# A change to a kernel

A Trainium2 kernel in raw Bass. Each change is traced through the code before it is run; then its result is given, and at the end why.

## The inputs

From the reference program:

~~~python
D_MODEL = 1024
BATCH = 1
SEQ = 256
DEPTH = 4
CHUNK = 64
N_MIXERS = 3
N_LAYERS_A = (DEPTH + 2) // 3
N_LAYERS_B = (DEPTH + 1) // 3
N_LAYERS_C = DEPTH // 3
RMS_EPS = 1e-6
N_MOD = 6
D_FF = -(-8 * D_MODEL // (3 * 256)) * 256
M_D_INNER = 2 * D_MODEL
M_HEAD_DIM = 64
M_HEADS = M_D_INNER // M_HEAD_DIM
M_GROUPS = 8
M_D_STATE = 128
M_D_CONV = 4
M_CONV_DIM = M_D_INNER + 2 * M_GROUPS * M_D_STATE
M_D_IN_PROJ = M_D_INNER + M_CONV_DIM + M_HEADS
R_HEAD_DIM = 64
R_HEADS = D_MODEL // R_HEAD_DIM
R_DECAY_LORA = max(32, int(round(1.8 * D_MODEL ** 0.5 / 32)) * 32)
R_AAA_LORA = max(32, int(round(1.8 * D_MODEL ** 0.5 / 32)) * 32)
R_GATE_LORA = max(32, int(round(0.6 * D_MODEL ** 0.8 / 32)) * 32)
R_GN_EPS = 64e-5
F_HEAD_DIM = 64
F_HEADS = D_MODEL // F_HEAD_DIM
Q_BLOCK = 128
kernel_name = 'hybrid_ssd_rwkv7_fox_adaln_trunk'
~~~

The reference program's inputs, by name, type and shape:

~~~text
x: float32 [1, 256, 1024]
c: float32 [1, 1024]
ada_w: float32 [4, 1024, 6144]
ada_b: float32 [4, 6144]
norm1_w: float32 [4, 1024]
norm2_w: float32 [4, 1024]
ffn_w1: float32 [4, 1024, 2816]
ffn_w3: float32 [4, 1024, 2816]
ffn_w2: float32 [4, 2816, 1024]
m_in_w: float32 [2, 1024, 6176]
m_conv_w: float32 [2, 4, 4096]
m_conv_b: float32 [2, 4096]
m_dt_bias: float32 [2, 32]
m_A_log: float32 [2, 32]
m_D: float32 [2, 32]
m_norm_w: float32 [2, 2048]
m_out_w: float32 [2, 2048, 1024]
r_mix: float32 [1, 6, 1024]
r_w_rkv: float32 [1, 3, 1024, 1024]
r_w0: float32 [1, 1024]
r_w1: float32 [1, 1024, 64]
r_w2: float32 [1, 64, 1024]
r_a0: float32 [1, 1024]
r_a1: float32 [1, 1024, 64]
r_a2: float32 [1, 64, 1024]
r_g1: float32 [1, 1024, 160]
r_g2: float32 [1, 160, 1024]
r_k_k: float32 [1, 1024]
r_k_a: float32 [1, 1024]
r_r_k: float32 [1, 16, 64]
r_lnx_w: float32 [1, 1024]
r_lnx_b: float32 [1, 1024]
r_out_w: float32 [1, 1024, 1024]
f_qkvf_w: float32 [1, 1024, 3088]
f_fgate_b: float32 [1, 16]
f_q_norm_w: float32 [1, 64]
f_k_norm_w: float32 [1, 64]
f_out_w: float32 [1, 1024, 1024]
~~~

## The kernel

This version passes the check below. Parts that the changes do not touch are left out, as marked.

~~~python
from contextlib import ExitStack
import math
import numpy as np
import concourse.bass as bass
from concourse import mybir
ALU = mybir.AluOpType
ACT = mybir.ActivationFunctionType
AX = mybir.AxisListType
F32 = mybir.dt.float32
F32R = mybir.dt.float32r
P = 128
D = 1024
S = 256
DEPTH = 4
KD = D // P
TT = S // P
# ... lines 17 to 25 left out
R_H = 16
# ... lines 27 to 33 left out
UNIT = 1024
SLOT = 2 * UNIT
RING = 4
UNITS = 5
# ... lines 38 to 69 left out
def trunk(nc, t, out):
    with ExitStack() as ctx:
        def sb(name, shape):
            return ctx.enter_context(nc.sbuf_tensor(name, shape, F32))
        def sem(name):
            return ctx.enter_context(nc.semaphore(name))
# ... lines 76 to 93 left out
        after = sb("after", [P, P])
# ... lines 95 to 113 left out
        w_hi = ctx.enter_context(nc.sbuf_tensor("w_hi", [P, UNITS, UNIT], F32R))
        w_lo = ctx.enter_context(nc.sbuf_tensor("w_lo", [P, UNITS, UNIT], F32R))
# ... lines 116 to 144 left out
        x_rows = carve(2048, TT, D)
# ... lines 146 to 148 left out
        xd = carve(8192, TT, M_IN)
# ... lines 150 to 153 left out
        m_pieces = part("m_pieces", 18048, TT, 96)
# ... lines 155 to 159 left out
        dtv = carve(18560, 5, TT, M_H)
        fqk = carve(0, 2, KD, S)
        fv = carve(4096, TT, D)
# ... lines 163 to 166 left out
        fst = carve(14080, 4, 2, R_H)
        ffv = carve(14208, 5, TT, R_H)
        f_pieces = part("f_pieces", 16640, TT, 96)
# ... lines 170 to 174 left out
        NE = 2 * R_H
# ... lines 176 to 187 left out
        r_vt = hT[:, :, :].rearrange("p a b -> p (a b)").rearrange("p (t d) -> p t d", t=TT)
        r_bt = arena[:, 0:2048].rearrange("p (t d) -> p t d", t=TT)
        r_kt = arena[:, 4096:6144].rearrange("p (t d) -> p t d", t=TT)
# ... lines 191 to 238 left out
        def rows(w, n0, nn):
            return w[:, n0:n0 + nn].rearrange("(k p) n -> p k n", p=P)
# ... lines 241 to 245 left out
        def load_ada(l, i):
            m, k = divmod(i, 4)
            add(("ada", l, i), (slice(0, SLOT), t["ada_w"][l][256 * k:256 * k + 256, m * D:(m + 1) * D].rearrange(
                "(k p) n -> p k n", p=P), P, D))
        def load_cols(how, key, w, n0):
            how(key, (slice(0, SLOT), rows(w, n0, 256), P, 256))
        def load_down(how, key, w, i):
            how((*key, i), (slice(0, SLOT), w[256 * i:256 * i + 256, :].rearrange("(k p) n -> p k n", p=P), P, D))
# ... lines 254 to 270 left out
        for l in range(DEPTH):
# ... lines 272 to 283 left out
            elif l % 3 == 1:
                for i in range(2):
                    load_cols(add, ("rkv", 1, i), t["r_w_rkv"][0, 1], i * 256)
                add(("lora",), (slice(0, 512), rows(t["r_w1"][0], 0, LORA), P, LORA),
                    (slice(512, 1024), rows(t["r_a1"][0], 0, LORA), P, LORA),
                    (slice(1024, 2048), t["r_w2"][0], (0, 64), 0),
                    (slice(1024, 2048), t["r_a2"][0], (64, 128), 0))
                add(("g1",), (slice(0, 1280), rows(t["r_g1"][0], 0, LORA_G), P, LORA_G))
                for j, i in [(1, 2), (1, 3)] + [(j, i) for j in (0, 2) for i in range(4)]:
                    load_cols(add, ("rkv", j, i), t["r_w_rkv"][0, j], i * 256)
                add(("g2",), (slice(0, 1024), t["r_g2"][0, 0:128], (0, 128), 0),
                    (slice(1024, 2048), t["r_g2"][0, 128:160], (0, 32), 0))
# ... lines 296 to 324 left out
        mark = {}
# ... lines 326 to 330 left out
        def _(pe):
            jobs = {"act": 0, "dve": 0, "aux": 0}
            def open_bank(who):
                n = jobs[who]
                if n >= 2:
                    pe.wait_ge(act_free if who == "act" else dve_free, n - 1)
                return (psum_act if who == "act" else psum_dve)[n % 2]
            def close_bank(who, last):
                jobs[who] += 1
                last.then_inc(act_full if who == "act" else dve_full, 1)
                return jobs[who]
# ... lines 342 to 351 left out
            def close_two(who, first, second):
                jobs[who] += 2
                full = {"act": act_full, "dve": dve_full, "aux": aux_full}[who]
                first.then_inc(full, 1)
# ... lines 356 to 366 left out
            def note(name):
                mark[name] = (jobs["act"], jobs["dve"])
# ... lines 369 to 388 left out
            def mm3(o, l, r, start=True, stop=True):
                mm(o, l[0], r[0], start, False)
                mm(o, l[0], r[1], False, False)
                return mm(o, l[1], r[0], False, stop)
            count = {"which": 0, "unit": 0, "unit_used": 0, "down": 0}
            def next_unit():
                u = count["unit"]
                count["unit"] += 1
                pe.wait_ge(split_ready, u + 1)
                return w_hi[:, u % UNITS, :], w_lo[:, u % UNITS, :]
            def unit_read(last):
                count["unit_used"] += 1
                last.then_inc(unit_used, 1)
                unit_release.append((unit_used, count["unit_used"]))
            def bank_read(who):
                unit_release.append(({"act": act_full, "dve": dve_full}[who], jobs[who]))
            def down(key, nk, rhs, between, ready=None):
                d = count["down"]
                count["down"] += 1
                if d:
                    pe.wait_ge(acc_free, 4 * d)
                def place(f):
                    return psum_acc[f // 2][:, f % 2 * S:(f % 2 + 1) * S], slice(f * P, (f + 1) * P)
                for k in range(nk - 2):
                    if ready:
                        ready(k)
                    w = next_unit()
                    for f in range(KD):
                        o, fs = place(f)
                        start = k == 0 and f % 2 == 0
                        last = mm3(o, (w[0][:, fs], w[1][:, fs]), rhs(k), start, False)
# ... lines 420 to 424 left out
                w = [next_unit() for k in ends]
                unit_release.extend([(acc_full, 4 * d + 4)] * 2)
                for f in range(KD):
                    o, fs = place(f)
                    for k, stop in zip(range(2), (False, True)):
                        last = mm3(o, (w[k][0][:, fs], w[k][1][:, fs]), rhs(ends[k]), False, stop)
# ... lines 431 to 434 left out
            def h_parts(k, r=slice(0, S)):
                need = KD * (count.get("split norms", 0) - 1) + k + 1
                if need > count.get("h waited", 0):
                    pe.wait_ge(h_split, need)
                    count["h waited"] = need
                return h_hi2[count["which"]][:, k, r], h_lo[:, k, r]
            def two_tiles(who):
                b = open_bank(who)
                for u in range(2):
                    w = [v.rearrange("p (k c) -> p k c", k=KD) for v in next_unit()]
                    for k in range(KD):
                        last = mm3(b[:, u * S:(u + 1) * S], (w[0][:, k, :], w[1][:, k, :]), h_parts(k), k == 0, k == KD - 1)
                    if u == 0:
                        unit_read(last)
                close_bank(who, last)
                bank_read(who)
            def h_high(k):
                need = KD * (count["split norms"] - 1) + k + 1
                pe.wait_ge(h_hi_ready, need)
                return h_hi2[count["which"]][:, k, :]
            def first_tiles(who, narrow=False, more=None):
# ... lines 456 to 460 left out
                else:
                    if narrow:
                        bn = open_bank("act")
                    b, b2 = open_bank(who), open_bank(more) if more else None
                w = [[v.rearrange("p (k c) -> p k c", k=KD) for v in next_unit()] for u in range(2)]
# ... lines 466 to 474 left out
                if more:
                    w.append([v.rearrange("p (k c) -> p k c", k=KD) for v in next_unit()])
# ... lines 477 to 479 left out
                for k in range(KD):
                    low = h_parts(k)[1]
                    if narrow:
                        last = mm(bn[0:M_H, 0:S], wn_hi[:, k, :], low, False, k == KD - 1)
                        if k == KD - 1:
                            close_bank("act", last)
# ... lines 486 to 489 left out
                close_bank(who, last)
                bank_read(who)
                if more:
                    for k in range(KD):
                        last = mm(b2[:, 0:S], w[2][0][:, k, :], h_parts(k)[1], False, k == KD - 1)
                    unit_read(last)
                    w = [v.rearrange("p (k c) -> p k c", k=KD) for v in next_unit()]
                    for k in range(KD):
                        last = mm3(b2[:, S:2 * S], (w[0][:, k, :], w[1][:, k, :]), h_parts(k), k == 0, k == KD - 1)
                    close_bank(more, last)
                    bank_read(more)
            def two_tiles_raw(key, who, src):
                n = arrive(pe, key)
                w = slot(n).rearrange("p (k c) -> p k c", k=KD)
                b = open_bank(who)
# ... lines 505 to 507 left out
                close_bank(who, last)
                freed(key, who)
            def narrow(part, copied, heads):
                read_out("act", copied)
                b = open_bank("act")
                for tt in range(TT):
                    last = mm(b[:, tt * heads:(tt + 1) * heads], part[0:heads, tt * P:(tt + 1) * P], ident[0:heads, 0:heads])
                close_bank("act", last)
            def reduce_part(l, m):
                pe.wait_ge(ada_used, ada_place[l, 4 * m + 3] + 1)
                v = part_sum(l, m)
                b = open_bank("dve")
                for k in range(KD):
                    last = mm(b[:, k:k + 1], v[:, k * P:(k + 1) * P], ones[:, 0:1])
                close_bank("dve", last)
            def part_as_rows(l, m):
                pe.wait_ge(ada_used, ada_place[l, 4 * m + 3] + 1)
                v = part_sum(l, m)
                b = open_bank("act")
                for j in range(4):
                    last = mm(b[32 * j:32 * j + 32, 0:S], ones[:, 0:32], v[:, j * S:(j + 1) * S])
                count["rows copied"] = close_bank("act", last)
            def rows_as_columns():
                read_out("act", count["rows copied"])
                b = open_bank("dve")
                for hf in range(2):
                    last = tr(b[:, hf * P:(hf + 1) * P], part_rows[:, hf * P:(hf + 1) * P])
                close_bank("dve", last)
# ... lines 536 to 540 left out
            def running_sums(a, heads, turn):
                pe.wait_ge(a_ready, turn)
                b = open_bank("dve")
                mm(b[:, 0:heads], after[:, :], a[:, 0, :])
                close_bank("dve", mm(b[:, heads:2 * heads], upto[:, 0:P], a[:, 1, :]))
            def sum_rows(pieces, turn):
                pe.wait_ge(pieces_ready, turn)
                b = open_bank("dve")
                for tt in range(TT):
                    last = tr(b[0:96, tt * P:(tt + 1) * P], pieces[:, tt, :].bitcast(F32))
                return close_bank("dve", last)
            norms = [0]
            def norm(l, which):
                bank = []
                def pair(j):
                    if not bank:
                        bank.append(open_bank("act"))
                    added = count["down"] and j < 2
                    if added:
                        pe.wait_ge(pair_added, 2 * (count["down"] - 1) + j + 1)
                    for k in (2 * j,) if added else (2 * j, 2 * j + 1):
                        if not added:
                            pe.wait_ge(nsq_ready, 5 * norms[0] + (j + 1 if j < 3 else k - 2))
                        last = mm(bank[0][:, 0:S], ones[:, :], nsq[:, k, :], k == 0, k == KD - 1)
                    if j < 3:
                        return
                    close_bank("act", last)
                    if l and which == 0:
                        reduce_part(l, 2)
                    if count["down"]:
                        keep_busy(5 if which else 8 if l == 1 else 2)
                    norms[0] += 1
                    count["which"] = which
                    if (l, which) == (1, 0):
                        all_read_out()
                    else:
                        count["split norms"] = count.get("split norms", 0) + 1
                return pair
            def x_out(j):
                pe.wait_ge(acc_free, 8 * DEPTH - 4 + j + 1)
                who = ("act", "dve")[j % 2]
                b = open_bank(who)
                for tt in range(TT):
                    for u in range(2):
                        last = tr(b[:, (2 * tt + u) * P:(2 * tt + u + 1) * P], x[:, 2 * j + u, tt * P:(tt + 1) * P])
                close_bank(who, last)
# ... lines 587 to 599 left out
            def mamba(o):
# ... lines 601 to 607 left out
                if count["down"]:
                    pe.wait_ge(acc_free, 4 * count["down"])
                place = {"step": 0}
                def weave(steps):
                    for at in range(place["step"], place["step"] + steps):
                        g, u, k = at // (2 * KD), at // KD % 2, at % KD
                        if k == 0:
                            place["w"] = [v.rearrange("p (k c) -> p k c", k=KD) for v in next_unit()]
                        w_h, w_l = place["w"]
                        last = mm3(psum_acc[g][:, u * S:(u + 1) * S], (w_h[:, k, :], w_l[:, k, :]), h_parts(k), k == 0, k == KD - 1)
# ... lines 618 to 625 left out
                def score(g):
                    b = open_bank("act")
                    mm(b[:, 0:256], xbcT[:, 16 + g, 0:P], xbcT[:, 24 + g, :])
                    close_bank("act", mm(b[:, 256:384], xbcT[:, 16 + g, P:S], xbcT[:, 24 + g, P:S]))
                for j in range(8):
                    b = open_bank("dve")
                    for tt in range(TT):
                        for u in range(2):
                            last = tr(b[:, (2 * tt + u) * P:(2 * tt + u + 1) * P], xbcT[:, 2 * j + u, tt * P:(tt + 1) * P])
                    close_bank("dve", last)
# ... lines 636 to 647 left out
                for h in range(M_H + 4):
                    if h < M_H:
# ... lines 650 to 652 left out
                        b = open_bank("act")
                        this = sel_r[0:96, h:h + 1].broadcast_to([96, P])
                        mm(b[:, 0:384], this, m_rows[0:96, :], True, False)
                        close_bank("act", mm(on_diagonals(b), neg_r[:, :], repeated(ident_r), False, True))
                        weave(1)
                    if h >= 4 and h % 2 == 0:
                        p = (h - 4) // 2
                        pe.wait_ge(gmat_ready, M_H * o + 2 * p + 2)
                        b = open_bank("dve")
                        for tt in range(TT):
                            for q in range(2):
                                hh, oo = 2 * p + q, slice(HD * q, HD * q + HD)
                                last = mm(b[oo, tt * P:256], xd[:, tt, hh * HD:(hh + 1) * HD], gm[:, hh % 4, 256 * tt:256 + 128 * tt], tt == 0, tt == 1)
                        close_bank("dve", last)
                note(("z", o))
                def square_sums(g):
                    pe.wait_ge(sq_ready, M_G * o + g + 1)
                    b = open_bank("act")
                    mm(b[:, 0:256], ones[:, :], sqz[:, 2 * g, :], True, False)
                    close_bank("act", mm(b[:, 0:256], ones[:, :], sqz[:, 2 * g + 1, :], False, True))
# ... lines 673 to 678 left out
                for i in range(WOVEN, BEFORE_SUMS):
                    two_tiles("act")
                    note(("zdone", o, i))
                for g in range(EARLY):
                    square_sums(g)
                for i in range(BEFORE_SUMS, M_G):
                    two_tiles("act")
                    note(("zdone", o, i))
                pe.wait_ge(woven_read, WOVEN * (o + 1))
                down(("mout", o), M_KT, lambda k: (y_hi[:, k, :], y_lo[:, k, :]), norm(3 * o, 1), normed)
            def fox():
                pe.wait_ge(wn_split, 2)
                note("fox")
                def head_sums(j):
                    pe.wait_ge(f_sq, j + 1)
                    b = open_bank("dve")
                    close_bank("dve", mm(b[:, :], halves[:, :], fsq[:, j % 2, :]))
                for i in range(8):
                    if i == 0:
                        copied = jobs["act"] + 1
                        first_tiles("act", narrow=True)
                    else:
                        two_tiles("act")
                    if i == 1:
                        narrow(f_narrow, copied, R_H)
                    if i == 6:
                        running_sums(ffv[:, 3], R_H, 2)
# ... lines 706 to 726 stand in the diff
                        for tt in range(TT):
                            last = tr(b[0:96, tt * P:(tt + 1) * P], f_pieces[:, tt, :].bitcast(F32))
                        rows_at = close_bank("act", last)
                note("foxhead")
                pe.wait_ge(f_qk, 8)
                pe.wait_ge(acc_free, 4 * count["down"])
                pe.wait_ge(aux_free, jobs["aux"])
                pe.wait_ge(selectors_ready, 3)
                read_out("act", rows_at)
                mark["foxaux"] = jobs["aux"]
                pair_out = {}
                def heads(p):
                    if p < R_H // 2:
                        if p >= 2:
                            pe.wait_ge(f_exp, 2 * p - 2)
                        b = [psum_acc[(mark["foxaux"] + 2 * p + q) % 4] for q in range(2)]
                        for q in range(2):
                            this = sel_r[0:96, 2 * p + q:2 * p + q + 1].broadcast_to([96, P])
                            mm(b[q][:, 0:384], this, f_rows[0:96, :], True, False)
                            mm(on_diagonals(b[q]), ident_r[:, :], repeated(neg_r), False, False)
                        last = [None, None]
                        for qs, cs, ks in ((slice(0, P), slice(0, P), slice(0, P)), (slice(P, S), slice(P, 384), slice(0, S))):
                            for q in range(2):
# ... lines 750 to 755 stand in the diff
                            pe.wait_ge(f_norm, hh + 1)
                            b = open_bank("act")
                            for c in range(3):
                                last = tr(b[:, c * P:(c + 1) * P], flg[:, hh % 6, c * P:(c + 1) * P])
                            close_bank("act", last)
                    if p >= 3:
                        read_out("act", mark["foxhead"][0] + 2 * (p - 3) + 2)
                        b = open_bank("dve")
                        for tt in range(TT):
                            for q in range(2):
                                hh, oo = 2 * (p - 3) + q, slice(HD * q, HD * q + HD)
                                last = mm(b[oo, tt * P:256], fv[:, tt, hh * HD:(hh + 1) * HD], fpT[:, hh % 4, 256 * tt:256 + P * tt], tt == 0, tt == 1)
                        pair_out[p - 3] = close_bank("dve", last)
                for p in range(R_H // 2 + 1):
                    heads(p)
                pe.wait_ge(f_exp, R_H)
                def ready(k):
                    if k in (1, 2):
                        heads(R_H // 2 + k)
                    read_out("dve", pair_out[k])
                down(("fout",), KD, lambda k: (o_hi[:, k, :], o_lo[:, k, :]), norm(2, 1), ready)
            def rwkv():
                note("rwkv")
                note("kproj")
                b, last = open_two("dve"), [None, None]
                w = [slot(arrive(pe, ("rkv", 1, i))).rearrange("p (k c) -> p k c", k=KD) for i in range(2)]
# ... lines 782 to 794 left out
                b = open_bank("act")
                for k in range(KD):
                    last = mm(b[0:64, 0:S], w1[:, k, :], r_xsA[:, k, :], k == 0, k == KD - 1)
                close_bank("act", last)
                pe.wait_ge(xs_ready, 2)
                b = open_bank("act")
                for k in range(KD):
                    last = mm(b[64:128, 0:S], a1[:, k, :], r_xsR[:, k, :], k == 0, k == KD - 1)
                close_bank("act", last)
                pe.wait_ge(xs_ready, 3)
                g1 = slot(arrive(pe, ("g1",)))[:, 0:1280].rearrange("p (k c) -> p k c", k=KD)
                b = open_bank("act")
# ... lines 807 to 810 left out
                close_bank("act", last)
                freed(("g1",), "act")
                read_out("act", mark["rwkv"][0] + 2)
                for j in range(4):
                    b, last = open_two("act"), [None, None]
                    for u in range(2):
                        c = (2 * j + u) * P
                        for m in range(2):
                            pr = slice(64 * m, 64 * m + 64)
# ... lines 820 to 822 left out
                    if u == 0:
                        w = slot(arrive(pe, key)).rearrange("p (k c) -> p k c", k=KD)
                        bk = open_bank("dve")
                    for k in range(KD):
                        last = mm(bk[:, u * S:(u + 1) * S], w[:, k, u * P:(u + 1) * P], r_xsB[:, k, :], k == 0, k == KD - 1)
                    if u:
                        close_bank("dve", last)
# ... lines 830 to 832 left out
                for i in range(4):
# ... lines 834 to 837 left out
                    for j in range(4):
                        pe.wait_ge(r_a2p, j + 1)
                        b = open_bank("dve")
                        close_bank("dve", mm(b[:, :], halves[:, :], arena[:, 4096 + NB * j:4096 + NB * (j + 1)]))
# ... lines 842 to 845 left out
                def turned(src):
                    for j in range(4):
                        b = open_bank("act")
                        for tt in range(TT):
                            for u in range(2):
                                last = tr(b[:, (2 * tt + u) * P:(2 * tt + u + 1) * P], src[:, 2 * j + u, tt * P:(tt + 1) * P])
                        close_bank("act", last)
# ... lines 853 to 855 left out
                def half(i):
                    return slice(64 * i, 64 * i + 64)
                def tokens(c):
                    return slice(c * CH, (c + 1) * CH)
                def gram(who, pair, lh, rh):
                    b, last = open_two(who), [None, None]
                    for e in range(8):
                        k, tt = 4 * pair + e // 2, e % 2
                        for q in range(2):
                            for par in range(2):
                                c = tokens(2 * tt + par)
# ... lines 867 to 877 left out
                def both(pair, lh):
                    n = jobs["aux"]
                    pe.wait_ge(aux_free, n)
                    for e in range(8):
                        k, tt = 4 * pair + e // 2, e % 2
                        for q in range(2):
                            b = psum_acc[(n + 2 * (e // 4) + q) % 4]
                            for par in range(2):
                                c = tokens(2 * tt + par)
# ... lines 887 to 893 left out
                pe.wait_ge(acc_free, 4 * count["down"])
                grown, N_read, P_read, X_read = {}, {}, {}, {}
                def product(lv, pair):
# ... lines 897 to 908 left out
                    for s in range(2):
                        b = open_bank("act")
# ... lines 911 to 913 left out
                        X_read[pair] = close_bank("act", last)
# ... lines 915 to 959 left out
                mark["solved"] = jobs["dve"]
                all_read_out()
                def chunk_round(banks, chunks, *terms):
                    last = [None, None]
                    for k in range(KD):
                        for n, (lh, rh) in enumerate(terms):
                            for s, c in enumerate(chunks):
                                tt, pr = c // 2, half(c % 2)
                                for q in range(2):
                                    h = 2 * k + q
                                    last[s] = mm(banks[s][half(q), k * HD:(k + 1) * HD], lh(pr, h, tt), rh(pr, h, tt),
                                                 n == 0, n == len(terms) - 1)
                    return last
                def by_head(v):
                    return lambda pr, h, tt: v[pr, tt, h * HD:(h + 1) * HD]
                def by_entry(v):
                    return lambda pr, h, tt: v[pr, 16 * (h // 8) + 8 * (h % 2) + 2 * (h % 8 // 2) + tt, :]
                G, H = by_entry(r_GH[:, :, 0, :]), by_entry(r_GH[:, :, 1, :])
                states = (by_head(r_bt), H), (by_head(r_kt), by_head(r_vt))
                first = jobs["aux"] + 1
# ... lines 980 to 990 left out
                pe.wait_ge(aux_free, first)
# ... lines 992 to 997 left out
                b = open_bank("dve")
                close_bank("dve", chunk_round((b,), (3,), (G, by_entry(r_Arb)))[0])
# ... lines 1000 to 1009 left out
                def gate_pair(j):
                    b = open_bank("act")
                    cc = [slice((2 * j + u) * P, (2 * j + u + 1) * P) for u in range(2)]
# ... lines 1013 to 1015 left out
                    mark["gate", j] = close_bank("act", last)
# ... lines 1017 to 1021 left out
                b = open_bank("dve")
                close_bank("dve", outer((b,), (3,))[0])
# ... lines 1024 to 1027 left out
                for j in range(4):
                    b = open_bank("dve")
                    close_bank("dve", mm(b[:, :], halves[:, :], arena[:, 12288 + NB * j:12288 + NB * (j + 1)]))
# ... lines 1031 to 1033 left out
                for j in range(4):
                    pe.wait_ge(r_a2p, 4 + j + 1)
                    b = open_bank("act")
                    close_bank("act", mm(b[:, :], halves[:, :], arena[:, NB * j:NB * (j + 1)]))
# ... lines 1038 to 1040 left out
            b = open_bank("act")
            close_bank("act", tr(b[:, 0:KD], vrow[0:KD, 0, :], KD))
# ... lines 1043 to 1045 left out
            for v in range(NVT):
                r = min(P, NVEC - v * P)
                b = open_bank("act")
                close_bank("act", tr(b[:, 0:r], vrow[0:r, v, :], r))
            pe.wait_ge(consts, 1)
            pe.wait_ge(x_landed, 16)
            for j in range(4):
                b = open_bank("act")
                for u in range(2):
                    for tt in range(TT):
                        last = tr(b[:, (2 * u + tt) * P:(2 * u + tt + 1) * P], x_rows[:, tt, (2 * j + u) * P:(2 * j + u + 1) * P])
                close_bank("act", last)
# ... lines 1058 to 1073 left out
        def _(dve):
# ... lines 1075 to 1082 left out
            def take():
                dve.wait_ge(dve_full, job[0] + 1)
                return psum_dve[job[0] % 2]
            def give(ins):
                job[0] += 1
                ins.then_inc(dve_free, 1)
                dve.wait_ge(dve_free, job[0])
# ... lines 1090 to 1124 left out
            at = {"load": 0, "unit": 0}
            keys = list(key_of)
            def stream(until):
                if not rwkv_done[0]:
                    until = min(until, before_rwkv)
                while at["load"] < len(loads):
                    n = at["load"]
                    if n in unit_of:
                        while at["unit"] < unit_of[n] + 2:
                            u = at["unit"]
                            if u >= until:
                                return
                            dve.wait_ge(hi_ready, u + 1)
                            raw = unit_view(n, u - unit_of[n])
                            o = w_lo[:, u % UNITS, :]
                            hi = w_hi[:, u % UNITS, :].bitcast(F32)
                            if len(raw.shape) == 3:
                                o, hi = (v.rearrange("p (k c) -> p k c", k=KD) for v in (o, hi))
                            tell(V.tensor_tensor(o, raw, hi, ALU.subtract), split_ready, hold=False)
                            at["unit"] += 1
                        release[n] = (split_ready, unit_of[n] + 2)
                    elif keys[n][0] == "ada":
                        if u_next(n) >= until:
                            return
                        adaln(*keys[n][1:])
                    at["load"] += 1
# ... lines 1151 to 1177 left out
            def sum_pieces(sums, rest, pieces, heads, signs, negated=None):
                b = take()
                for tt in range(TT):
                    tell(V.tensor_scalar(sums[:, tt, :], b[:, tt * heads:(tt + 1) * heads], signs[tt], None, ALU.mult))
# ... lines 1182 to 1228 left out
            def ffn(l):
                f0 = first_unit("up", l, 0, 0)
                def low(i):
                    v = slice(2 * i, 2 * i + 2)
                    dve.wait_ge(g_hi_ready, KF // 2 * l + i + 1)
                    tell(V.tensor_tensor(flat(g_lo[:, v, :]), gx[:, i % 3, :], flat(g_hi[:, v, :]).bitcast(F32), ALU.subtract), g_split, hold=False)
                stream(f0 + UNITS)
                for i in range(KF // 2):
                    stream(f0 + 4 * i + 2 + UNITS)
                    b = take()
                    dve.wait_ge(act_free, mark[("ffn", l)][0] + i + 1)
# ... lines 1240 to 1243 left out
                if l in (1, 2):
                    split_narrow(l + 1, R_H if l == 1 else M_H)
# ... lines 1246 to 1250 left out
            def mamba(o):
                f0 = first_unit("xbc", o, 0)
                stream(f0 + UNITS)
# ... lines 1254 to 1257 left out
                for j in range(16):
                    stream(f0 + 2 * j + UNITS)
# ... lines 1260 to 1276 left out
                tell(V.scalar_tensor_tensor(out=dtv[:, 4], in0=dtv[:, 3], scalar=-1.0,
                                            in1=rowb[:, 64 + o * 32:96 + o * 32].unsqueeze(1).broadcast_to([P, TT, M_H]),
                                            op0=ALU.mult, op1=ALU.mult), a_ready)
                for j in range(8):
                    b = take()
                    for tt in range(TT):
                        ins = V.tensor_tensor(xd[:, tt, 256 * j:256 * j + 256].rearrange("p (h d) -> p h d", h=4),
                                              b[:, tt * 256:(tt + 1) * 256].rearrange("p (h d) -> p h d", h=4),
                                              dtv[:, 3, tt, 4 * j:4 * j + 4].unsqueeze(2).broadcast_to([P, 4, HD]), ALU.mult)
                        give(ins) if tt else tell(ins)
# ... lines 1287 to 1290 left out
                    if j == 4:
                        stream(f0 + 36)
                    if j == 7:
                        stream(f0 + 37)
                a0 = mark[("head", o)][0]
# ... lines 1296 to 1299 left out
                for h in range(M_H):
# ... lines 1301 to 1304 left out
                    if h in REFILL:
                        stream(f0 + 32 + UNITS + 1 + REFILL.index(h))
                pair_out(14)
                pair_out(15)
                def gated(g):
                    stream(f0 + 32 + 2 * g + UNITS)
                    if g < WOVEN:
                        dve.wait_ge(woven_read, WOVEN * o + g + 1)
                    else:
                        dve.wait_ge(act_free, mark[("zdone", o, g)][0])
                    tell(V.tensor_tensor(flat(xbcT[:, 2 * g:2 * g + 2, :]), flat(xbcT[:, 2 * g:2 * g + 2, :]), zs[:, g % 2, :], ALU.mult), yz_ready)
                def normed(g):
# ... lines 1317 to 1321 left out
                    v = slice(2 * g, 2 * g + 2)
# ... lines 1323 to 1330 left out
                    normed(g - EARLY)
                    gated(g)
                stream(m0 + UNITS)
                for g in range(EARLY, M_G):
                    normed(g)
                    stream(m0 + UNITS + g - EARLY)
                for k, m in MIXER_REDUCED.items() if o == 0 else ():
                    stream(m0 + min(k + 1, M_KT - 3) + UNITS)
                    reduced_part(0, m)
                stream(m0 + M_KT + UNITS - 3)
            def fox():
                f0 = first_unit("qkv", 0)
                stream(f0 + UNITS)
                tell(V.memset(f_pieces[:, :, :].bitcast(F32), 0.0))
                def scaled(i):
                    dve.wait_ge(f_rs, i + 1)
                    m, j = i // 4, i % 4
                    v = flat(fqk[:, m, 2 * j:2 * j + 2, :])
                    tell(V.scalar_tensor_tensor(out=v, in0=v, scalar=qkw[:, m:m + 1], in1=frs[:, i % 2, :], op0=ALU.mult, op1=ALU.mult), f_qk)
                for i in range(8):
                    stream(f0 + 2 * i + 2 + UNITS)
                    if i == 4:
                        dve.wait_ge(dt_e, 2)
                        tell(V.scalar_tensor_tensor(out=ffv[:, 3], in0=ffv[:, 0], scalar=0.0, in1=ffv[:, 2], op0=ALU.min, op1=ALU.subtract), a_ready)
                    if i == 5:
                        sum_pieces(ffv[:, 0], ffv[:, 2], f_pieces, R_H, (1.0, -1.0))
                    b = take()
# ... lines 1358 to 1369 stand in the diff
                    if p < R_H // 2:
                        for h in (2 * p, 2 * p + 1):
                            dve.wait_ge(aux_full, x0 + h + 1)
                            for blk, r in enumerate(spans):
                                tell(V.tensor_reduce(fst[:, 1, blk, h:h + 1], psum_acc[(x0 + h) % 4][:, r], AX.X, ALU.max, negate=True),
                                     f_max if blk else dve_step)
                    if 1 <= p < R_H // 2 + 1:
                        h0 = 2 * p - 2
                        dve.wait_ge(f_exp, h0 + 2)
                        tell(V.reciprocal(fst[:, 3, :, h0:h0 + 2], fst[:, 2, :, h0:h0 + 2]))
                        for h in (h0, h0 + 1):
# ... lines 1381 to 1390 stand in the diff
                rs = r_hid[:, 2, :]
                tell(V.memset(rs, 1.0))
                tell(V.memset(rs.rearrange("p (c t) -> p c t", c=NC)[:, :, 0:1], 0.0))
                def mixed(mi, buf, k):
                    return V.scalar_tensor_tensor(out=buf[:, k, :], in0=r_dx[:, k, :], scalar=col("r_mix", mi * KD + k),
                                                  in1=hT[:, k, :], op0=ALU.mult, op1=ALU.add)
                def inputs(mi, buf):
                    for k in range(KD):
                        tell(mixed(mi, buf, k), xs_ready if k == KD - 1 else dve_step)
                def key_out(j):
                    b = take()
                    give(V.tensor_copy(flat(r_k[:, 2 * j:2 * j + 2, :]), b[:, :]))
                def key_scaled(j):
                    v = slice(2 * j, 2 * j + 2)
                    tell(V.tensor_tensor(r_xsA[:, v, :], r_k[:, v, :], wide("r_k_k", 2 * j, 2), ALU.mult), k_scaled)
                for k in range(KD):
                    dve.wait_ge(h_ready, k + 1)
                    tell(V.tensor_tensor(r_dx[:, k, 1:S], hT[:, k, 0:S - 1], hT[:, k, 1:S], ALU.subtract))
                    tell(V.tensor_scalar(r_dx[:, k, 0:1], hT[:, k, 0:1], -1.0, None, ALU.mult))
                    tell(mixed(1, r_xsB, k), xk_ready)
                inputs(3, r_xsA)
                inputs(4, r_xsR)
                inputs(5, r_xsV)
                key_out(0)
                key_out(1)
                dve.wait_ge(act_full, m0 + 2)
                inputs(0, r_xsR)
# ... lines 1418 to 1451 left out
                def unit(v, u):
# ... lines 1453 to 1457 left out
                def both(pair, near, near_mask, far):
                    for i in range(2):
                        for q in range(2):
                            b = take_aux()[:, :].rearrange("p (e a d) -> p e a d", e=4, a=2)
                            E = slice(8 * (2 * pair + q) + 4 * i, 8 * (2 * pair + q) + 4 * i + 4)
                            tell(V.tensor_tensor(near[:, E, :], b[:, :, 0, :], every(near_mask, 4), ALU.mult))
                            give_aux(V.tensor_tensor(far[:, E, :], b[:, :, 1, :], every(upto_c[:, :], 4), ALU.mult))
                def first_inverses(pair):
                    both(pair, r_Z, level[:, 0, :], r_Arb)
                    for u in (2 * pair, 2 * pair + 1):
                        tell(V.tensor_tensor(unit(r_Z, u), unit(r_Z, u), every(eye_c[:, :]), ALU.add), inverse_ready)
                def product(lv, pair):
                    for h in range(2):
                        b = take()
                        give(V.tensor_tensor(unit(r_P, 2 * pair + h), blocks(b), every(level[:, lv, :]), ALU.mult))
# ... lines 1473 to 1505 left out
                def shifted(c):
                    b = take()
                    cs = slice(c * CH, (c + 1) * CH)
# ... lines 1509 to 1519 left out
                for c in range(1, NC):
                    b = take()
                    cs = slice(c * CH, (c + 1) * CH)
                    dve.wait_ge(act_free, mark["chunks"][0] + 4 + c + 1)
# ... lines 1524 to 1530 left out
                def low(j):
                    v = slice(2 * j, 2 * j + 2)
                    dve.wait_ge(ry_hi_ready, j + 1)
                    tell(V.tensor_tensor(flat(ry_lo[:, v, :]), flat(r_k[:, v, :]), flat(ry_hi[:, v, :]).bitcast(F32), ALU.subtract), ry_split, hold=False)
                for j in range(4):
# ... lines 1536 to 1542 left out
                    dve.wait_ge(act_free, mark["gate", j])
# ... lines 1544 to 1573 left out
            for j in (1, 3):
                b = take()
                give(V.tensor_copy(x_rows[:, :, 2 * j * P:(2 * j + 2) * P], b[:, :].rearrange("p (t d) -> p t d", t=TT)))
                tell(V.memset(small[:, 2:3], 0.0), rows_dve)
        @block.scalar
        def _(act):
# ... lines 1580 to 1587 left out
            def take():
                act.wait_ge(act_full, job[0] + 1)
                return psum_act[job[0] % 2]
            def give(ins):
                job[0] += 1
                ins.then_inc(act_free, 1)
                act.wait_ge(act_free, job[0])
# ... lines 1595 to 1601 left out
            def stream(until):
                if not rwkv_done[0]:
                    until = min(until, before_rwkv)
                while at[0] < min(until, n_units[0]):
                    u = at[0]
                    n = split_loads[u // 2]
                    if u % 2 == 0:
                        act.wait_ge(landed[n % RING], arrive_at[n])
                    if u >= UNITS:
                        act.wait_ge(*unit_release[u - UNITS])
                    o = w_hi[:, u % UNITS, :]
                    raw = unit_view(n, u % 2)
                    if len(raw.shape) == 3:
                        o = o.rearrange("p (k c) -> p k c", k=KD)
                    tell(A(o, raw, ACT.Copy), hi_ready)
                    at[0] += 1
# ... lines 1618 to 1645 left out
            def ffn(l):
                f0 = first_unit("up", l, 0, 0)
                def high(i):
                    act.wait_ge(dve_free, mark[("ffn", l)][1] + i + 1)
                    tell(A(flat(g_hi[:, 2 * i:2 * i + 2, :]), gx[:, i % 3, :], ACT.Copy), g_hi_ready)
                for i in range(KF // 2):
                    stream(f0 + 4 * i + UNITS)
# ... lines 1653 to 1656 left out
                    stream(f0 + 4 * i + 2 + UNITS)
# ... lines 1658 to 1668 left out
            def log1p_exp(v, heads):
                b = take()
                give(A(v[:, 0], b[:, 0:TT * heads].rearrange("p (t h) -> p t h", t=TT), ACT.Copy))
# ... lines 1672 to 1674 left out
            def mamba(o):
                f0 = first_unit("xbc", o, 0)
                stream(f0 + UNITS)
# ... lines 1678 to 1686 left out
                d0 = mark[("conv", o)][1]
                def bank_of(j):
                    return d0 + j
# ... lines 1690 to 1700 left out
                for j in range(16):
                    stream(f0 + 2 * j + UNITS)
# ... lines 1703 to 1710 left out
                stream(f0 + 32 + UNITS)
# ... lines 1712 to 1717 left out
                for h in range(M_H):
# ... lines 1719 to 1725 left out
                    if h in REFILL:
                        stream(f0 + 32 + UNITS + 1 + REFILL.index(h))
                def gated(g):
                    stream(f0 + 32 + 2 * g + UNITS)
# ... lines 1730 to 1765 left out
                for k in MIXER_REDUCED if o == 0 else ():
                    stream(m0 + k + UNITS - 1)
                    rows_out()
                stream(m0 + M_KT + UNITS - 2)
            def fox():
                f0 = first_unit("qkv", 0)
                stream(f0 + UNITS)
                b = take()
                give(A(f_narrow[0:R_H, :], b[0:R_H, 0:S], ACT.Identity, bias=nbias[0:R_H, 2:3]))
                def project(i):
                    b = take()
                    m, j = i // 4, i % 4
                    tell(A(fsq[:, i % 2, :], b[:, :], ACT.Square), f_sq)
                    give(A(flat(fqk[:, m, 2 * j:2 * j + 2, :]), b[:, :], ACT.Copy))
                def inv_rms(i):
                    act.wait_ge(dve_free, mark["fox"][1] + i + 1 + (i >= 5))
                    tell(A(frs[:, i % 2, :], frs[:, i % 2, :], ACT.Ln, scale=1.0 / HD, bias=epsc[:, 0:1]))
                    tell(A(frs[:, i % 2, :], frs[:, i % 2, :], ACT.Exp, scale=-0.5), f_rs)
                for i in range(8):
                    stream(f0 + 2 * i + UNITS)
                    project(i)
                    if i == 1:
                        log1p_exp(ffv, R_H)
                    stream(f0 + 2 * i + 2 + UNITS)
                    if i:
                        inv_rms(i - 1)
                inv_rms(7)
# ... lines 1793 to 1800 stand in the diff
                        for h in (2 * p, 2 * p + 1):
                            act.wait_ge(f_max, h + 1)
                            b = psum_acc[(x0 + h) % 4]
                            tell(A(flg[:, h % 6, 0:P], b[:, 0:P], ACT.Exp, bias=fst[:, 1, 0, h:h + 1], accum_out=fst[:, 2, 0, h:h + 1]))
                            ins = A(flg[:, h % 6, P:384], b[:, P:384], ACT.Exp, bias=fst[:, 1, 1, h:h + 1], accum_out=fst[:, 2, 1, h:h + 1])
                            tell(ins, f_exp)
                    if p >= 2:
                        for h in (2 * p - 4, 2 * p - 3):
                            b = take()
# ... lines 1810 to 1815 stand in the diff
                give(A(r_hid[0:64, 0, :], b[0:64, 0:S], ACT.Tanh))
                b = take()
                give(A(r_hid[64:128, 0, :], b[64:128, 0:S], ACT.Copy))
                b = take()
                tell(A(r_hgS[:, 0, :], b[:, 0:S], ACT.Sigmoid))
                give(A(r_hgS[0:32, 1, :], b[0:32, S:2 * S], ACT.Sigmoid))
                for j in range(4):
                    for dst, w in ((r_s, "r_w0"), (r_a, "r_a0")):
                        b = take()
                        for u in range(2):
                            k = 2 * j + u
                            ins = A(dst[:, k, :], b[:, u * S:(u + 1) * S], ACT.Sigmoid, bias=col(w, k))
                            give(ins) if u else tell(ins)
                def features(dst, j):
                    b = take()
                    give(A(flat(dst[:, 2 * j:2 * j + 2, :]), b[:, :], ACT.Copy))
                def tokens(dst):
                    for j in range(4):
                        b = take()
                        give(A(dst[:, :, 256 * j:256 * j + 256], b[:, :].rearrange("p (t d) -> p t d", t=TT), ACT.Copy))
                log_exp_table()
                act.wait_ge(r_v2a, 1)
                tell(A(flat(r_s), flat(r_s), ACT.Exp, scale=-E_HALF), r_a2v)
                for j in range(4):
                    act.wait_ge(k_scaled, j + 1)
                    if j == 0:
                        act.wait_ge(dve_free, mark["kproj"][1] + 4)
# ... lines 1843 to 1845 left out
                for j in range(4):
                    act.wait_ge(dve_free, mark["ksum"][1] + j + 1)
# ... lines 1848 to 1871 left out
                def key_tokens():
                    for j in range(4):
                        b = take()
                        for q in range(2):
                            E = 16 * (j // 2) + 8 * q + 4 * (j % 2)
                            ins = A(r_KU[:, E:E + 4, 0, :].rearrange("p (k t) d -> p t k d", t=TT),
                                    b[:, :].rearrange("p (t k q d) -> p q t k d", t=TT, k=2, q=2)[:, q], ACT.Copy)
# ... lines 1879 to 1895 left out
                act.wait_ge(dve_full, mark["solved"])
# ... lines 1897 to 1909 left out
                for j in range(4):
                    act.wait_ge(dve_free, mark["gn"][1] + j + 1)
# ... lines 1912 to 1919 left out
                for j in range(4):
                    act.wait_ge(r_gated, j + 1)
                    v = slice(2 * j, 2 * j + 2)
# ... lines 1923 to 1940 left out
            for dst, src in (
                    (nbias[0:M_H, 0:2], t["m_dt_bias"].rearrange("a h -> h a")),
                    (nbias[0:R_H, 2:3], t["f_fgate_b"].rearrange("a h -> h a"))):
# ... lines 1944 to 1965 left out
            for j in (0, 2):
                b = take()
                give(A(x_rows[:, :, 2 * j * P:(2 * j + 2) * P], b[:, :].rearrange("p (t d) -> p t d", t=TT), ACT.Copy))
                tell(A(small[:, 0:1], epsc[:, 2:3], ACT.Copy), rows_act)
        @block.gpsimd
        def _(pool):
# ... lines 1972 to 2021 left out
            for l in range(1, DEPTH):
                pool.wait_ge(acc_free, 8 * l - 4)
                if l == 1:
                    pool.dma_start(wnar[:, :, 0:R_H], t["f_qkvf_w"][0][:, 3 * D:].rearrange("(k p) n -> p k n", p=P)).then_inc(wdt_landed, 16)
# ... lines 2026 to 2028 left out
        def _(sp):
# ... lines 2030 to 2041 left out
            for j in range(4):
                sp.wait_ge(rows_dve if j % 2 else rows_act, j // 2 + 1)
                cs = slice(2 * j * P, (2 * j + 2) * P)
# ... lines 2045 to 2065 left out
~~~

## The check

Each version is built for the chip and then run in the instruction-level simulator with its race detector on. The run must end, and the outputs must be finite and agree with the reference within bounds. A version can fail by a data race, a semaphore race, a deadlock, NaN or inf, wrong values, a read of memory that it has not written, or a refusal by the build. The simulator fills memory that was never written with NaN and refuses most reads of bytes that still belong to an earlier tile.

## Change 1, to the kernel above

~~~diff
--- before.py
+++ after.py
@@ -706,21 +706,27 @@
                     if i:
                         head_sums(i - 1)
                 head_sums(7)
-                for i in range(4):
-                    b = open_bank("dve")
-                    first = count["unit"] % UNITS
-                    for u in range(2):
-                        next_unit()
+                value_job = {}
+                def value_steps(n0, n1):
+                    if n0 == 0:
+                        value_job["bank"] = open_bank("dve")
+                        value_job["first"] = count["unit"] % UNITS
+                        for u in range(2):
+                            next_unit()
+                    b, first = value_job["bank"], value_job["first"]
                     def unit_pair(w, k):
                         at = w[:, first, k * P:(k + 1) * P]
                         return bass.AP(w, at.offset, [[UNITS * UNIT, P], [((first + 1) % UNITS - first) * UNIT, 2], [1, P]])
-                    for tt in range(TT):
-                        for k in range(KD):
-                            last = mm3(b[:, tt * 256:(tt + 1) * 256], h_parts(k, slice(tt * P, (tt + 1) * P)),
-                                       (unit_pair(w_hi, k), unit_pair(w_lo, k)), k == 0, k == KD - 1)
-                    close_bank("dve", last)
-                    bank_read("dve")
-                    bank_read("dve")
+                    for n in range(n0, n1):
+                        tt, k = n // KD, n % KD
+                        last = mm3(b[:, tt * 256:(tt + 1) * 256], h_parts(k, slice(tt * P, (tt + 1) * P)),
+                                   (unit_pair(w_hi, k), unit_pair(w_lo, k)), k == 0, k == KD - 1)
+                    if n1 == TT * KD:
+                        close_bank("dve", last)
+                        bank_read("dve")
+                        bank_read("dve")
+                for i in range(3):
+                    value_steps(0, TT * KD)
                     if i == 0:
                         pe.wait_ge(pieces_ready, 2)
                         b = open_bank("act")
@@ -750,6 +756,8 @@
                                 rr = slice(HD * q, HD * q + HD)
                                 last[q] = mm(b[q][:, cs], fqk[rr, 0, p, qs], fqk[rr, 1, p, ks], False, True)
                         close_two("aux", *last)
+                    if 1 <= p <= 3:
+                        value_steps(*((0, 8), (8, 11), (11, TT * KD))[p - 1])
                     if 2 <= p < R_H // 2 + 2:
                         for q in range(2):
                             hh = 2 * (p - 2) + q
@@ -1358,12 +1366,14 @@
                     give(V.tensor_copy(frs[:, i % 2, :], b[:, :]))
                     if i:
                         scaled(i - 1)
-                for i in range(4):
+                def values_out(i):
+                    b = take()
+                    give(V.tensor_copy(fv[:, :, 256 * i:256 * i + 256], b[:, :].rearrange("p (t d) -> p t d", t=TT)))
+                for i in range(3):
                     stream(f0 + 16 + 2 * i + UNITS)
                     if i == 0:
                         scaled(7)
-                    b = take()
-                    give(V.tensor_copy(fv[:, :, 256 * i:256 * i + 256], b[:, :].rearrange("p (t d) -> p t d", t=TT)))
+                    values_out(i)
                 x0 = mark["foxaux"]
                 spans = slice(0, P), slice(P, 384)
                 for p in range(R_H // 2 + 3):
@@ -1381,10 +1391,14 @@
                             for blk, r in enumerate(spans):
                                 tell(V.tensor_scalar(flg[:, h % 6, r], flg[:, h % 6, r], fst[:, 3, blk, h:h + 1], None, ALU.mult),
                                      f_norm if blk else dve_step)
+                    if p == 3:
+                        values_out(3)
                     if p >= 3:
                         b = take()
                         tell(V.tensor_copy(o_hi[:, p - 3, :], b[:, 0:256]))
                         give(V.tensor_tensor(o_lo[:, p - 3, :], b[:, 0:256], o_hi[:, p - 3, :].bitcast(F32), ALU.subtract))
+                    if p >= R_H // 2:
+                        stream(f0 + 30 + 2 * min(p - R_H // 2, 1))
                 stream(first_unit("fout", 0) + KD + UNITS - 3)
             def rwkv():
                 m0 = mark["rwkv"][0]
@@ -1793,8 +1807,8 @@
                 b = take()
                 tell(A(f_rows[0:96, P:384], b[0:96, 0:S], ACT.Copy))
                 give(A(f_rows[0:96, 0:P], b[0:96, 0:P], ACT.Copy))
-                stream(f0 + 24 + UNITS - 1)
-                d0 = mark["foxhead"][1]
+                stream(f0 + 20 + UNITS)
+                d0 = mark["foxhead"][1] + 1
                 x0 = mark["foxaux"]
                 for p in range(R_H // 2 + 2):
                     if p < R_H // 2:
@@ -1810,6 +1824,8 @@
                             if p >= 4:
                                 act.wait_ge(dve_full, d0 + p - 3)
                             give(A(fpT[:, h % 4, :], b[:, 0:384], ACT.Copy))
+                    if 4 <= p <= 6:
+                        stream(f0 + 25 + p)
                 stream(first_unit("fout", 0) + KD + UNITS - 2)
             def rwkv():
                 b = take()
~~~

### Trace

1. The hunks in order.
   - PE, values: the four-trip value loop becomes `value_steps(n0, n1)`, run whole for i = 0..2. It touches a `psum_dve` bank, `dve_full`, `dve_free`, `split_ready`, `unit_release`, `w_hi`/`w_lo` and the h parts.
   - PE, `heads(p)`: the fourth value tile is spread over p = 1, 2, 3 as steps 0-8, 8-11 and 11-16.
   - DVE, values: `values_out(i)` is split out and its loop stops at i = 2, so `stream` stops at f0+25 where it went to f0+27.
   - DVE, head loop: `values_out(3)` at p == 3, and `stream(f0 + 30 + 2 * min(...))` at p >= 8.
   - ACT, before the heads: `stream(f0 + 20 + UNITS)` replaces f0+28, and `d0` gains 1.
   - ACT, head loop: `stream(f0 + 25 + p)` at the end of trips 4, 5 and 6.

2. Does the split value tile keep its PSUM group intact? The group for tt=0 is steps 0..7 and ends in trip 1. Step 8 has k == 0 and clears the bank's written-bits, as the PSUM page of the Trainium skill states, but columns 0-255 have finished accumulating by then. Steps 8-10 run in trip 2, 11-15 in trip 3. Scores between them go to `psum_acc` and transposes to `psum_act`. The pair outputs open a dve bank only at p >= 3, below the closing call. No other job uses the open bank.

3. Operands and unit indices. `first` is stored before the two `next_unit()` calls at n0 == 0 and kept in `value_job`. For tile 3 it is (f0+22) % 5, and `unit_pair` forms the same view as before. The two `bank_read("dve")` calls append releases for f0+22 and f0+23 at p = 3. Nothing else in `heads` appends to `unit_release`, so the list stays in unit order.

4. Job counts on dve. `note("foxhead")` now records three value jobs, and the fourth closes before pair 0. DVE takes it by `values_out(3)` before its `take()` for pair 0 in trip 3, so both sides agree. ACT reuses `fpT` slots at p >= 4 with `act.wait_ge(dve_full, d0 + p - 3)`. At p = 4, pair 0 must be out: foxhead[1] + 1 (value) + 1 (pair 0) = d0 + 1. The added 1 is right.

5. Do units 22 and 23 arrive for tile 3? ACT streams to f0+25. Its last unit there, f0+24, waits for the release of f0+19, which is value tile 1 closing. That tile needs units 18 and 19, already split by DVE's `stream(f0+21)`. DVE's i = 2 call splits through f0+24. PE in trip 1 then finds 22 and 23, and its bank needs only value tile 1 copied. This part runs.

6. What may alias? `flg` is now written by ACT while PE still reads the h parts. The lines placing `flg`, `fpT` and h_lo are left out, so this is not judged. `fv` at 4096 was already live during all heads. Its last quarter is written at DVE trip 3, and pair 0's matmul reads it in `heads(3)`.

7. That last point needs a look. In `heads(3)` PE closes the value tile and then, for pair 0, waits `read_out("act", ...)` and opens a dve bank. Pair 0 reads `fv` heads 0 and 1, columns 0-127, written by `values_out(0)`. Columns 768-1023 are heads 12-15, first read by pair 6 in `heads(9)`. Opening pair 1's bank or a later one waits until the value tile is freed, so pair 6 is ordered behind `values_out(3)`.

8. ACT's new streams: can each be met where it stands? Units from f0: q and k take 8 x 2 = 16, values 4 x 2 = 8, so `down(("fout",), ...)` takes f0+24 as its k = 0 unit. In `stream`, unit u runs `act.wait_ge(*unit_release[u - UNITS])` with UNITS = 5.
   - p = 4: until f0+29, units f0+25..f0+28, releases f0+20..f0+23. These are value tiles 2 and 3. Tile 3 closed before pair 0, and ACT had already waited for pair 0 in this trip. Met.
   - p = 5: until f0+30, so u = f0+29, which needs release f0+24.
   - p = 6: until f0+31, so u = f0+30, which needs release f0+25.

9. Who gives release f0+24? Only PE inside `down`, after reading that unit at k = 0. The exact increment is on left-out lines, but any increment there follows the start of `down`. Before `down`, PE must finish `for p in range(R_H // 2 + 1): heads(p)` and pass `pe.wait_ge(f_exp, R_H)`, that is 16. `f_exp` is raised by ACT, two per trip: after trip 5 it is 12, and it reaches 16 only in trip 7. ACT is held at the end of trip 5 by the release. The cycle is closed: ACT trip 5 -> PE `down` k = 0 -> `f_exp` 16 -> ACT trips 6 and 7.

10. Is there an escape? The cap `min(until, n_units[0])` does not bind, since fout and later ffn units remain. The cap on `before_rwkv` concerns layer 1, which is over. Could f0+24 be counted wrongly? The passing streams agree: at i = 7 ACT goes to f0+21, whose last unit f0+20 waits for f0+15, exactly the last k tile's second unit. The old f0+28 waited at most for f0+22, a value unit. ACT had never asked for a fout release before its head loop ended. The other queues cannot help: `heads(7)` passes its wait on f_exp 12, then stops while opening act banks for h = 10 and 11, as ACT has not emptied those of h = 8 and 9. DVE in trip 7 waits for f_exp 14.

11. DVE's new streams, briefly. At p = 8, f0+30 also depends on release f0+24, but there DVE has already freed pair 5, and PE `down` k = 0 needs only pair 0 and unit f0+24, already split. At p = 9, f0+32 needs release f0+26, given at k = 2 after `heads(10)`, whose bank needs only pair 5 freed. Those would be met if ACT got through its loop.

12. Weighing. Job counts, PSUM group and unit order of the moved tile hold. The possible aliasing of `flg` rests on unseen lines. The ACT stream at p = 5 waits on an increment that itself waits for ACT's trip 7, on every schedule. The forecast is that the run stops in the fox heads with ACT, PE and DVE waiting on each other.

Verdict before the run: it deadlocks (chance of passing: 4 in 100).

### Result

The version deadlocked.

~~~text
DeadlockException: Deadlock detected!
simulate(): machine quiescent with 17 timeline(s) still parked — deadlock:
  Core 0: ACT waits for PE, PE waits for ACT.
  Core 0: ACT is stuck at I-21247 (Activation, kernel.py:1630): unit_used (Sem118) is 136 and must be >= 137. PE I-8903 (Matmult, kernel.py:377) would add 1, but comes 50 instructions after I-8846, where PE is stuck; 127 more instructio
~~~

## Trying a fix

Step 9 of the trace already found this: ACT's `unit_used` wait for 137, at 136, fits the release of f0+24; PE's I-8903 lies 50 instructions beyond stuck I-8846. The repair must drop in-loop requests past f0+29, whose releases require `down`, and keep the trip-4 stream.

~~~diff
--- before.py
+++ after.py
@@ -1825,6 +1825,6 @@
                                 act.wait_ge(dve_full, d0 + p - 3)
                             give(A(fpT[:, h % 4, :], b[:, 0:384], ACT.Copy))
-                    if 4 <= p <= 6:
-                        stream(f0 + 25 + p)
+                    if p == 4:
+                        stream(f0 + 29)
                 stream(first_unit("fout", 0) + KD + UNITS - 2)
             def rwkv():
~~~

Trip 4 needs only releases through f0+23, from the closed value tiles. ACT then reaches trip 9 and requests f0+29 after the loop. DVE may wait for that unit at p = 8, but it has already raised `f_norm` to 16 and freed pair 5, so PE can run `heads(9)` and `heads(10)` inside `down`. The remaining risk is aliasing or load order on left-out lines after trip 5, which the deadlock may have hidden. Chance of passing: 86 in 100.

The patched version passed the check.

The run bears out that the cycle is gone and that DVE's targets at p = 8 and 9 can stay; the patched version was not run on a chip. The patch cures the fault and gives up ACT's fout prefetch in trips 5 and 6. "must drop in-loop requests past f0+29" is too strong: from the end of trip 7 all 16 `f_exp` are given and release f0+24 can come, so by the code `stream(f0 + 30)` could stand there; that was not run.

## Why change 1 failed

A ring refill may be asked for only where the reader of the unit it replaces can finish without anything that the waiting engine does after that point. That comes from `act.wait_ge(*unit_release[u - UNITS])` and from `pe.wait_ge(f_exp, R_H)` before `down`. Before the change, ACT's bound f0+28 reached back only to a value unit, and fout releases were asked for after the head loop.

A chip would hang too: both waits are real semaphore waits, and the hang page of the Trainium skill names an unsatisfiable set of waits as a cause.

The trace in hindsight. The forecast of a deadlock was right. Steps 8 and 9 decided it. Step 12 puts DVE into the cycle wrongly: the message names ACT and PE alone, and by the code DVE is only held behind them, at its wait for `f_exp` 14.

Step 11 is false where it says "PE `down` k = 0 needs only pair 0 and unit f0+24". By the code, k = 0 also comes after `heads(8)` and `pe.wait_ge(f_exp, R_H)`, as step 9 itself had it. The slip did not touch the verdict, and the patched version keeps DVE's streams and passes.

Step 9 rested on left-out lines for the increment; the message supplies it as `unit_used`, by a PE matmul. Step 6 left the aliasing of `flg` open; the patched version keeps the moved value tile and passes, so the checker finds no fault there.

To carry over. When a prefetch through a ring is moved into a loop, take the last unit of each new bound, subtract the ring size, and check that the reader of that older unit can finish without anything that the waiting engine does after the request, in a later trip of the loop or behind it.
